# A change to a kernel

A Trainium2 kernel in raw Bass. Each change is traced through the code before it is run; then its result is given, and at the end why.

## The inputs

From the reference program:

~~~python
D_MODEL = 1024
BATCH = 1
SEQ = 512
DEPTH = 2
D_MIX = D_MODEL
W_CONV = D_MIX // 4
W_GLA = D_MIX // 4
W_MLA = D_MIX // 4
W_CFM = D_MIX // 4
SC_WIDTH = 3
GLA_HEADS = 4
GLA_DV = W_GLA // GLA_HEADS
GLA_DK = GLA_DV // 2
GLA_LOWRANK = 16
GLA_TAU = 16.0
GLA_CHUNK = 64
MLA_HEADS = 4
MLA_V_DIM = W_MLA // MLA_HEADS
MLA_NOPE = 64
MLA_ROPE = 32
MLA_Q_RANK = 256
MLA_KV_RANK = 128
ROPE_BASE = 10000.0
Q_BLOCK = 128
CFM_WIDTH = 31
D_FF = 2816
FFN_CONV_WIDTH = 3
DN_ALPHA = (2.0 * DEPTH) ** 0.25
DN_BETA = (8.0 * DEPTH) ** -0.25
EPS = 1e-5
SPLIT_SIZES = (
    W_CONV, W_CONV, W_CONV,
    GLA_HEADS * GLA_DK, GLA_HEADS * GLA_DK, W_GLA, W_GLA,
    GLA_LOWRANK, GLA_LOWRANK,
    MLA_Q_RANK, MLA_KV_RANK, MLA_ROPE,
    2 * W_CFM,
)
D_IN = sum(SPLIT_SIZES)
DEPTH_2 = 1
CTX_LEN = 256
GRID_W = 64
MIX_W = 2 * D_MODEL
SSD_HEADDIM = 64
SSD_W = 3 * MIX_W // 4
SSD_HEADS = SSD_W // SSD_HEADDIM
SSD_GROUPS = 4
SSD_HPG = SSD_HEADS // SSD_GROUPS
SSD_STATE = 128
def setup_inputs(seed=0):
    out = dict(first_inputs(seed))
    for name, value in second_inputs(seed + 1).items():
        if name != "x":
            out[name + "_2"] = value
    return out
def setup_inputs(seed=0):
    import zlib
    import numpy as np
    out = dict(_drawn_inputs(seed))
    spreads = {}
    factors = {'b_gla_a': 8.0,
     'g_gla_head': 6.704,
     'g_mla_q': 6.305,
     'g_mla_kv': 4.272,
     'g_cfm_ln': 5.17,
     'b_cfm_ln': 4.92,
     'g_branch': 3.417,
     'ctx_2': 7.158,
     'c_ctx_2': 8.0,
     'b_mod_2': 2.88,
     'norm1_w_2': 5.312,
     'norm2_w_2': 3.384,
     'conv_b_2': 21.996,
     'd_skip_2': 35.232,
     'ssd_norm_w_2': 6.205,
     'pool_scale_2': 2.799,
     'router_b_2': 6.975,
     'b1_2': 24.877,
     'b2_2': 64.0,
     'final_norm_w_2': 8.148}
    for name, (base, spread) in spreads.items():
        noise = np.random.default_rng([zlib.crc32(name.encode()), seed]).standard_normal(out[name].shape)
        drawn = base * np.exp(spread * noise) if base else spread * noise
        out[name] = jnp.asarray(drawn.astype(out[name].dtype))
    for name, factor in factors.items():
        out[name] = (out[name] * factor).astype(out[name].dtype)
    return out
~~~

## The kernel

This version passes the check below. Parts that the changes do not touch are left out, as marked.

~~~python
from contextlib import ExitStack
import numpy as np
import concourse.bass as bass
from concourse import mybir
P = 128
T = 512
TB = T // P
D = 1024
KD = D // P
DEPTH = 2
D_FF = 2816
KF = D_FF // P
HEADS = 4
DK = 32
DV = 64
NOPE = 64
ROPE = 32
MIX = 256
SUB = 16
NSUB = P // SUB
CFM_TAPS = 31
FFN_TAPS = 3
GLA_TAU = 16.0
GRID_W = 64
GRID_ROWS = T // GRID_W
POOL_WINDOWS = (2, 4, 8, 16)
POOL_PAD = max(POOL_WINDOWS) // 2
CTX = 256
CB = CTX // P
NB = TB + CB
GROUPS = 4
HPG = 6
SSD_HEADS = GROUPS * HPG
HEAD_W = 64
SSD_W = SSD_HEADS * HEAD_W
GW = HPG * HEAD_W
XC = SSD_W // P
SSD_TAPS = 5
DT_W = 2 * SSD_HEADS
EXPERTS = 32
TOP_K = 4
SPLITS = 6
MOE_TILES = 3 * KD
NSPLIT = 3
ACT_SLOTS = 9
ROWS_X = 2 * T
NO_LOGIT = -3e38
# ... lines 48 to 53 stand in the diff
EPS2 = 1e-6
RING = 8
TILE = 1024
TWO_PI = 2.0 * np.pi
WORK = 26016
ROUNDER = float(1.5 * 2 ** 23)
F32 = mybir.dt.float32
F32R = mybir.dt.float32r
I32 = mybir.dt.int32
ALU = mybir.AluOpType
ACT = mybir.ActivationFunctionType
AX = mybir.AxisListType.X
COMMON_COLS = [("ln_in_g", 8), ("ln_in_b", 8)]
LAYER_COLS = [("sc_w", 6), ("gla_b", 2), ("gla_head_g", 2), ("mla_q_g", 2), ("mla_kv_g", 1), ("cfm_w", 62),
              ("cfm_g", 2), ("cfm_b", 2), ("branch_g", 8), ("ln1_g", 8), ("ln1_b", 8),
              ("ffn_w", 3 * 2 * KF), ("ln2_g", 8), ("ln2_b", 8)]
BLOCK2_COLS = [("cond", 16), ("b_mod", 48), ("norm1_w", 8), ("norm2_w", 8), ("final_w", 8),
               ("conv_w", SSD_TAPS * (XC + 2 * GROUPS)), ("conv_b", XC + 2 * GROUPS), ("ssd_norm_w", XC), ("pool_scale", 4)]
ROWS = [("dt_bias", DT_W), ("a_log", DT_W), ("d_skip", SSD_HEADS), ("router_b", EXPERTS)]
CONST_COLS = [("ident", P), ("ones", P), ("ones_d", P), ("ones_mix", P), ("heads64", P), ("upto", P), ("after", P),
              ("inv_freq", 1), ("eps", 1), ("sin_sign", 1), ("eps2", 1), ("before", P), ("from", P), ("pool_share", len(POOL_WINDOWS) * GRID_W)]
def offsets(spec, start=0):
    out, at = {}, start
    for name, n in spec:
        out[name] = (at, n)
        at += n
    return out, at
COMMON_AT, at_ = offsets(COMMON_COLS)
LAYER_AT, LAYER_N = offsets(LAYER_COLS)
BLOCK2_AT, BLOCK2_N = offsets(BLOCK2_COLS, at_ + DEPTH * LAYER_N)
NCOLS = BLOCK2_N
ROW_AT, NROWS = offsets(ROWS)
CONST_AT, NCONST = offsets(CONST_COLS)
PROJ = ["a0", "a1", "gate0", "gate1", "misc", "ckv", "cq0", "cq1", "q", "k",
# ... lines 88 to 93 left out
class Count:
# ... lines 95 to 98 left out
    def up(self, *names):
        self.n += 1
        for name in names:
            self.note(*name)
        return 1
    def all_but(self, last):
        return max(self.n - last, 0)
    def close(self):
        self.found[("per_turn", self.key)] = (self.key, self.n)
def build(nc, io, marks, found):
    with ExitStack() as ctx:
        def sb(name, shape, dt=F32):
            return ctx.enter_context(nc.sbuf_tensor("sb_" + name, shape, dt))
        def sem(name):
            return ctx.enter_context(nc.semaphore(name))
        pe_done, act_done, dve_done = sem("pe_done"), sem("act_done"), sem("dve_done")
        moe_pe_done, moe_act_done, moe_dve_done = sem("moe_pe_done"), sem("moe_act_done"), sem("moe_dve_done")
# ... lines 116 to 125 left out
        s_lo = sem("weight_lo_made")
        s_freed = sem("weight_parts_used")
# ... lines 128 to 136 left out
        s_tile = [sem(f"weight_slot{r}_loaded") for r in range(RING)]
        bank_pairs = [ctx.enter_context(nc.psum_tensor(f"bank{i}", [P, 1024], F32)) for i in range(4)]
        banks = [bank_pairs[i // 2][:, i % 2 * 512:(i % 2 + 1) * 512] for i in range(8)]
# ... lines 140 to 144 left out
        ring = sb("ring", [P, RING, TILE])
# ... lines 146 to 162 left out
        def const(name):
            a, n = CONST_AT[name]
            return consts[:, a:a + n]
        def col(l, name, i=0):
            a = COMMON_AT[name][0] if l is None else at_ + l * LAYER_N + LAYER_AT[name][0]
# ... lines 168 to 243 left out
        probe = sb("probe", [P, 1])
# ... lines 245 to 277 left out
        picks = parts("picks", TB * EXPERTS, 4)[:].rearrange("p (b e) c -> p b e c", e=EXPERTS)
# ... lines 279 to 289 left out
        g_part, sig = region(D // 2), region(D // 2)
        u_part = rows(2, D // 2)
        biases_raw = work[:, raw_at:raw_at + 3 * D]
        idents = region(EXPERTS)
# ... lines 294 to 303 left out
        logits = rows(TB, EXPERTS + TOP_K)
        marked = rows(TB, EXPERTS + TOP_K)
        top8, sought = rows(TB, 8), rows(TB, 8)
        chosen, gate, rank = rows(TB, EXPERTS), rows(TB, EXPERTS), rows(TB, EXPERTS)
        gate_sum = region(TB)
        n_blk, blk_end, above = region(EXPERTS), region(EXPERTS), region(EXPERTS)
        of_block = region(EXPERTS)
# ... lines 311 to 313 left out
        table = rows(4, MAX_BLOCKS + 1).bitcast(I32)
        block = ctx.enter_context(nc.Block())
        def blocks_but_last(eng):
            return eng.value_load(table[0:1, 2, 0:1], min_val=EXPERTS - 1, max_val=MAX_BLOCKS - 1)
        def when(*name):
            return marks[name][1] if marks is not None else 1
        def reached(*name):
            return (sems[marks[name][0]], marks[name][1]) if marks is not None else (pe_done, 1)
        def in_turn(i, *name, more=True, back=0):
            key, count = marks[("moe" if more or back else "moe_last",) + name] if marks is not None else ("pe", 1)
            return i * per_turn(key) + (per_turn(key) * (1 - back) + count)
        def own_turn(i, did):
            return i * per_turn(did.key) + (per_turn(did.key) + did.n)
        def per_turn(key):
            return marks[("per_turn", key)][1] if marks is not None else 64
        def tile_at(n):
            return marks[("tile", n)][1] if marks is not None else n
        def bank_of(*name):
            return banks[marks[("bank",) + name][1] if marks is not None else 0]
        @block.sync
        def _(sp):
            sp.dma_start(consts[:], io["consts"]).then_inc(s_const, 16)
            for i in range(4):
                sp.dma_start(xT[:, 2 * i:2 * i + 2, :],
                             io["x"].rearrange("p (k t) -> p k t", t=T)[:, 2 * i:2 * i + 2, :]).then_inc(s_x[i], 16)
            sp.dma_start(cols[:], io["cols"]).then_inc(s_in, 16)
            sp.dma_start(pos_i[64:128, :], io["positions"].to_broadcast([64, T])).then_inc(s_pos, 16)
            sp.dma_start(rows_sb[:], io["rows"].to_broadcast([P, NROWS])).then_inc(s_pos, 16)
            n_tiles = io["wstream"].shape[0]
            for n in range(n_tiles):
                if n >= RING:
                    sp.wait_ge(s_used, n + 1 - RING)
                sp.dma_start(ring[:, n % RING, :], io["wstream"][tile_at(n)]).then_inc(s_tile[n % RING], 16)
                if n == RING + 1:
                    sp.wait_ge(dve_done, when("zeros"))
                    zeros = padc[:].rearrange("p a t -> p (a t)")[:, 0:D]
                    sp.dma_start(x_rows[T:, :].rearrange("(g p) d -> p g d", p=P),
                                 zeros.unsqueeze(1).to_broadcast([P, ROWS_X // P - TB, D])).then_inc(s_zero, 16)
            def load(e, t, signal, count):
                if t < 2 * KD:
                    src = io["w1"][bass.ds(e * KD + t % KD, 1)].rearrange("a p n -> p (a n)")
                    src = src[:, t // KD * TILE:(t // KD + 1) * TILE]
                else:
                    src = io["w2"][bass.ds(e * KD + t - 2 * KD, 1)].rearrange("a p n -> p (a n)")
                sp.wait_ge(signal, count)
                sp.dma_start(ring[:, t % RING, :], src).then_inc(s_tile[t % RING], 16)
            for t in range(RING):
                load(0, t, s_used, n_tiles + t + 1 - RING)
# ... lines 362 to 379 stand in the diff
            sp.wait_ge(dve_done, when("normed", ("final",), KD - 1))
            sp.dma_start(io["out"].rearrange("p (k t) -> p k t", t=T), xT[:]).then_inc(s_out, 16)
            sp.wait_ge(s_out, 16)
        @block.gpsimd
        def _(pool):
            pool.wait_ge(pe_done, when("full", "proj", 0, "cq1"))
            pool.dma_start(y_rows.rearrange("(g p) d -> p g d", p=P),
                           padc[:].rearrange("p a t -> p (a t)")[:, 0:D].unsqueeze(1).to_broadcast(
                               [P, ROWS_X // P, D])).then_inc(s_put, 16)
            did = Count("pool", found)
            for l in range(DEPTH):
                pool.wait_ge(dve_done, when("query", l, HEADS - 1))
                nc.gpsimd.memset(qdiag, 0.0).then_inc(pool_done, did.up(("qdiag_zero", l)))
            pool.wait_ge(pe_done, when("full", "up", DEPTH - 1, KF - 1, 1))
            pool.dma_start(hc, io["ctx"].rearrange("p (k t) -> p k t", t=CTX)).then_inc(s_ctx, 16)
            pool.wait_ge(act_done, when("norm_out", ("ln2", DEPTH - 1), KD - 1))
            pool.dma_start(residual.rearrange("p (k t) -> p k t", t=T), hT[:]).then_inc(s_res, 16)
            pool.wait_ge(s_res, 16)
            pool.wait_ge(dve_done, when("gated", Z_BESIDE - 1))
            pool.dma_start(hT[:], residual.rearrange("p (k t) -> p k t", t=T)).then_inc(s_res, 16)
            pool.wait_ge(pe_done, when("full", "yt", MIXED_ORDER[-1]))
            pool.dma_start(iota, io["iota"]).then_inc(s_iota, 16)
            for half in range(2):
                for at, name, n in ((0, "b1", 2 * D), (2 * D, "b2", D)):
                    pool.dma_start(biases_raw[half * 32:half * 32 + 32, at:at + n], io[name]).then_inc(s_bias, 16)
            nc.gpsimd.iota(slot_row, pattern=[[P, TB]], base=T, channel_multiplier=1,
                           allow_small_or_imprecise_dtypes=True).then_inc(pool_done, did.up())
            nc.gpsimd.iota(token_row, pattern=[[P, TB]], base=-T, channel_multiplier=1,
                           allow_small_or_imprecise_dtypes=True).then_inc(pool_done, did.up(("token_row",)))
            pool.wait_ge(pool_done, did.n)
            for i in range(P // EXPERTS):
                r = slice(i * EXPERTS, (i + 1) * EXPERTS)
                nc.gpsimd.tensor_copy(idents[r, :], const("ident")[r, r]).then_inc(pool_done, did.up(("idents",)))
# ... lines 413 to 416 left out
            def gather():
                nc.gpsimd.indirect_dma_start(out=block_rows, out_offset=None, in_=x_rows[:, :],
                    in_offset=bass.IndirectOffsetOnAxis(ap=idx_next, axis=0)).then_inc(s_got, 16)
            pool.wait_ge(dve_done, when("table"))
# ... lines 421 to 425 left out
            def pick_slots(turn_did, mark, j, e):
                nc.gpsimd.tensor_copy(slots, iota[:, bass.ds(j * P, P)]).then_inc(mark, turn_did.up())
                nc.gpsimd.tensor_copy(rank_e.unsqueeze(2), rank[:, :, bass.ds(e, 1)]).then_inc(mark, turn_did.up())
                nc.gpsimd.tensor_copy(picks_e[:], picks[:, :, bass.ds(e, 1), :].bitcast(F32).rearrange(
                    "p b e c -> p b (e c)")).then_inc(mark, turn_did.up())
            def block_of(i, ahead):
                e = pool.value_load(table[0:1, 0, bass.ds(i + ahead, 1)], min_val=0, max_val=EXPERTS - 1)
                return e, pool.value_load(table[0:1, 1, bass.ds(i + ahead, 1)], min_val=0, max_val=TB - 1)
# ... lines 434 to 449 left out
            def route(i, more):
                turn_did = Count("pool", found, ("moe" if more else "moe_last",))
# ... lines 452 to 454 left out
                if more:
# ... lines 456 to 458 left out
                    pool.wait_ge(moe_act_done, in_turn(i, "meta_kept", more=more))
                    nc.gpsimd.tensor_tensor(row_next, meta[:, 0:1], slot_row[:, bass.ds(j, 1)],
# ... lines 461 to 465 left out
                    after(turn_did, 2, (moe_pool_done, own_turn(i, turn_did)), (moe_pe_done, in_turn(i, "x_t", 1, back=1)))
# ... lines 467 to 472 left out
                    pool.wait_ge(moe_pe_done, in_turn(i, "y_bias", more=more))
                    nc.gpsimd.tensor_copy(sel, idents[:, bass.ds(e, 1)].to_broadcast([P, P])).then_inc(
                        moe_pool_done, turn_did.up(("sel",)))
                    after(turn_did, 3, (moe_pool_done, own_turn(i, turn_did)), (moe_act_done, in_turn(i, "y_kept", 1,
                        more=more)))
                    nc.gpsimd.indirect_dma_start(out=y_rows[:, :], out_offset=bass.IndirectOffsetOnAxis(ap=idx_cur,
                        axis=0), in_=y_slot, in_offset=None, compute_op=ALU.add).then_inc(s_put, 16)
                    turn_did.close()
            last = blocks_but_last(pool)
            with pool.Fori(0, last) as i:
                route(i, True)
            route(last, False)
        @block.tensor
        def _(pe):
# ... lines 487 to 489 left out
            def bank(*name):
                b = state["job"] % 8
                state["job"] += 1
                if holder[b] is not None:
# ... lines 494 to 504 left out
            def loaded(index):
# ... lines 506 to 508 left out
                pe.wait_ge(s_tile[n % RING], 16 * (n // RING + 1))
                return ring[:, n % RING, :]
# ... lines 511 to 515 left out
            def modulation(c):
                out = bank("mod_rows", c)
                pe.wait_ge(act_done, when("csil"))
                first = state["tile"] % RING
                for j in range(4):
                    loaded(MOD_AT + 4 * c + j)
                whole = min(4, RING - first)
# ... lines 523 to 553 left out
            def norm(tag, src, at, n, ones, center=True, width=T):
                if center and tag[0] == "in":
                    out = bank("mean", tag)
                    for k in range(n):
                        pe.wait_ge(s_x[k // 2], 16)
                        mm(out[:], ones, src[:, k, :], k == 0, k == n - 1, *(("mean", tag) if k == n - 1 else ()))
                if center and tag[0] == "cfm":
                    pe.wait_ge(dve_done, when("norm_in", tag))
                    chunks(("mean", tag), lambda k: ones, lambda k: src[:, k, :], n)
                chunks(("var", tag), lambda k: ones, lambda k: squares(width)[:, at + k, :], n, width=width,
# ... lines 564 to 588 left out
            ident, ones, ones_mix, ones_d = const("ident"), const("ones"), const("ones_mix"), const("ones_d")
            norm(("in",), xT, 0, KD, ones_d)
            for l in range(DEPTH):
# ... lines 592 to 595 left out
                norm(("kv", l), sq, 0, 1, ones, center=False)
# ... lines 597 to 680 left out
                for c in range(2):
                    norm(("gla", l, c), sq, c, 1, const("heads64"), center=False)
# ... lines 683 to 738 left out
                def up(t, c, v):
                    hi, lo = split_tile(t)
                    pe.wait_ge(dve_done, when("w_lo", l, t))
                    out = bank("up", l, c, v)
                    for k in range(KD):
                        three(out, hi, lo, h_hi, h_lo, k, k, k == 0, k == KD - 1,
                              *(("up", l, c, v) if k == KD - 1 else ()))
                    did.note("split_used", l, t)
                    used()
                def down(t, p, m):
# ... lines 749 to 751 left out
                    for c in range(8 * p, min(8 * p + 8, KF)):
                        if m == 0:
                            pe.wait_ge(dve_done, when("act_ff", l, c))
                        last = c in (8 * p + 7, KF - 1)
                        three(out, hi, lo, act_hi_ff, act_lo_ff, c % 8, c % ACT_SLOTS, c == 8 * p, last,
                              *(("down", l, p, m) if last else ()))
# ... lines 758 to 827 left out
            for b in range(NB):
                for d, tri in enumerate((const("upto"), const("from"))):
# ... lines 830 to 832 left out
            mm(bank("total")[:, 0:NB * DT_W], ones, la.rearrange("p b n -> p (b n)"), True, True, "total")
# ... lines 834 to 838 left out
            for s, (d, kind, b) in enumerate(SCAN):
                if kind == "c" and s in POOL_BEFORE:
                    pool_projection(POOL_BEFORE[s])
                if kind == "x":
# ... lines 843 to 850 left out
                    def segments(g):
                        pe.wait_ge(dve_done, when("seg_in", s, g))
                        for half in range(2):
                            mm(bank("seg", s, g, half)[:, 0:GW], const(("after", "before")[d]),
# ... lines 855 to 880 left out
            def bank_in(b, *name):
                if holder[b] is not None:
# ... lines 883 to 907 left out
            def out2_products(half, outs, j, i):
# ... lines 909 to 914 left out
                last = i == MIXED - 1
                mm(outs[j][:], hi, mixed_hi[k], i == 0, False)
                mm(outs[j][:], lo, mixed_hi[k], False, False)
                mm(outs[j][:], hi, mixed_lo[k], False, last,
                   *(("out2", 4 * half + j) if last else ("out2_used", n) if j == 3 else ()))
# ... lines 920 to 950 left out
            columns(("router",), w, lambda k: xT[:, k, :], EXPERTS, T, ("norm_out", ("x2",)))
# ... lines 952 to 958 left out
            for b in range(TB):
                mm(out[:, b * EXPERTS:(b + 1) * EXPERTS], logits_t[:, b * P:(b + 1) * P], idents, True, True,
# ... lines 961 to 970 left out
            for b in range(TB + 1):
                for c in range(min(b + 1, TB)):
                    mm(out[:, b * EXPERTS:(b + 1) * EXPERTS], const("before") if c == b else ones, chosen[:, c, :],
                       c == 0, c == min(b, TB - 1), *(("rank",) if (b, c) == (TB, TB - 1) else ()))
            assert state["stream"] == io["wstream"].shape[0] - PAD_TILES
            for b in range(8):
                if holder[b] is not None:
# ... lines 978 to 1012 left out
            pe.wait_ge(dve_done, when("table"))
# ... lines 1014 to 1016 left out
            def expert_block(i, more):
                turn_did = Count("pe", found, ("moe" if more else "moe_last",))
# ... lines 1019 to 1023 left out
                def product(t, left_hi, left_lo, out, k):
                    pe.wait_ge(s_lo, i * MOE_TILES + (t + 1))
# ... lines 1026 to 1030 left out
                    ins.then_inc(s_freed, 1)
                def act_turned(half):
                    pe.wait_ge(moe_dve_done, in_turn(i, "act", half, more=more))
# ... lines 1034 to 1037 left out
                pe.wait_ge(moe_dve_done, in_turn(i, "xg_kept", 1, back=1))
                pe.wait_ge(moe_pool_done, in_turn(i, "sel", back=1))
# ... lines 1040 to 1042 left out
                if more:
                    pe.wait_ge(moe_pool_done, in_turn(i, "pick", back=1))
# ... lines 1045 to 1050 left out
                pe.wait_ge(moe_act_done, in_turn(i, "y_kept", 1, back=1))
                bias(banks[4:6], 2 * D).then_inc(moe_pe_done, turn_did.up(("y_bias",)))
                pe.wait_ge(moe_dve_done, in_turn(i, "act_lo", 0, more=more))
                for k in range(3):
                    product(2 * KD + k, act_hi, act_lo, banks[4:6], k)
                if more:
                    pe.wait_ge(moe_act_done, in_turn(i, "meta_kept", more=more))
                act_turned(1)
                if more:
# ... lines 1060 to 1062 left out
                if more:
                    x_turned(1).then_inc(moe_pe_done, turn_did.up(("x_t", 1)))
                pe.wait_ge(moe_dve_done, in_turn(i, "act_lo", 1, more=more))
                for k in range(4, KD):
                    product(2 * KD + k, act_hi, act_lo, banks[4:6], k)
                if more:
                    turn_did.close()
            last = blocks_but_last(pe)
            with pe.Fori(0, last) as i:
                expert_block(i, True)
            expert_block(last, False)
            pe.wait_ge(dve_done, when("last_rows"))
            state["job"] = 0
            for m in range(KD):
                out = bank("sums", m)
                if m % 4 == 0:
                    pe.wait_ge(moe_act_done, in_turn(last, "y_kept", m // 4, more=False))
# ... lines 1080 to 1090 left out
        def _(act):
            did = Count("act", found)
            norms = []
            def deviation(tag, eps="eps", width=T, scale=1.0, out=None):
                if out is None:
# ... lines 1096 to 1099 left out
                nc.scalar.activation(probe[0:1, :], const("ones")[0:1, 0:1], ACT.Sqrt).then_inc(act_done, did.up())
                act.wait_ge(pe_done, when("full", "var", tag))
                act.wait_ge(act_done, did.n)
                nc.scalar.activation(out, bank_of("var", tag)[:, 0:width], ACT.Sqrt, bias=const(eps),
                    scale=scale).then_inc(act_done, did.up(("free", "var", tag), ("deviation", tag)))
# ... lines 1105 to 1127 left out
            for l in range(DEPTH):
# ... lines 1129 to 1142 left out
                deviation(("kv", l), scale=1.0 / P)
                deviation(("q", l))
                keep("a1"), keep("gate0", ACT.Sigmoid), keep("gate1", ACT.Sigmoid)
# ... lines 1146 to 1156 left out
                scale = (NOPE + ROPE) ** -0.5
# ... lines 1158 to 1176 left out
                keep("q", scale=DK ** -0.5)
                for i in range(HEADS * TB):
# ... lines 1179 to 1182 left out
                    nc.scalar.activation(score[:, i % 2, :], bank_of("score", l, i)[:], ACT.Copy,
                        scale=scale).then_inc(act_done, did.up(("free", "score", l, i), ("score_kept", l, i)))
# ... lines 1185 to 1192 left out
                    if i == DECAY_STEP + 1:
                        for d in range(2):
                            act.wait_ge(dve_done, when("la_abs", l, d))
                            nc.scalar.activation(e_la[:, d, :], e_la[:, d, :], ACT.Exp, scale=-1.0).then_inc(act_done,
                                did.up())
                        for d in range(2):
                            act.wait_ge(act_done, did.all_but(1))
                            nc.scalar.activation(e_la[:, d, :], e_la[:, d, :], ACT.Ln, bias=const("ones")[:,
# ... lines 1201 to 1207 left out
                for j in range(TB):
                    for d in range(2):
                        act.wait_ge(dve_done, when("kdec_arg", l, j, d))
                        nc.scalar.activation(kdec[:, d], kdec[:, d], ACT.Exp, scale=-1.0).then_inc(act_done,
                            did.up(("kdec_exp", l, j, d)))
                    for d in range(2):
                        if 0 < (TB - 1 - j, j)[d]:
# ... lines 1215 to 1219 left out
                            nc.scalar.activation(khat[:, d, j % 2, :], cpos[:, d, j * P:(j + 1) * P], ACT.Exp,
                                bias=cpos[:, d, a:a + 1], scale=-1.0).then_inc(act_done, did.up())
# ... lines 1222 to 1270 left out
                def round_tile_ff(t):
                    n = when("split", l, t)
                    act.wait_ge(s_tile[n % RING], 16 * (n // RING + 1))
                    act.wait_ge(pe_done, when("split_used", l, t - NSPLIT) if t >= NSPLIT else when("full", "var", ("ln1", l)))
                    nc.scalar.activation(split_hi[t % NSPLIT], ring[:, n % RING, :], ACT.Copy).then_inc(act_done,
# ... lines 1276 to 1387 left out
            nc.scalar.activation(dt[:], dt[:], ACT.Exp, scale=-1.0).then_inc(act_done, did.up())
            act.wait_ge(act_done, did.n)
            nc.scalar.activation(dt[:], dt[:], ACT.Ln, bias=const("ones")[:, 0:1]).then_inc(act_done,
# ... lines 1391 to 1416 left out
            for s, (d, kind, b) in enumerate(SCAN):
                if s in POOL_BEFORE:
                    pool_out(POOL_BEFORE[s])
                if kind == "x":
# ... lines 1421 to 1426 left out
                    for g in range(GROUPS):
                        if g >= 2:
                            act.wait_ge(pe_done, when("full", "yd", s, g - 2))
                        elif SCAN_BEFORE_X[s] is not None:
# ... lines 1431 to 1461 left out
            nc.scalar.activation(rs_tok[:], sumsq[:], ACT.Sqrt, bias=const("eps2"),
                scale=1.0 / SSD_W).then_inc(act_done, did.up(("tok_dev",)))
            def round_out2(n):
                half, i = divmod(n, MIXED)
                k, first = MIXED_ORDER[i], when("out2_tiles", half, i // 8)
                for j in range(4):
                    act.wait_ge(s_tile[(first + j) % RING], 16 * ((first + j) // RING + 1))
                if n >= 3:
                    act.wait_ge(pe_done, when("out2_used", n - 3))
                r = first % RING
                nc.scalar.activation(out2_hi[n % 3].rearrange("p (j m) -> p j m", m=P),
                    ring[:, r:r + 4, k % 8 * P:(k % 8 + 1) * P], ACT.Copy).then_inc(act_done, did.up(("out2_hi", n)))
            def round_mixed(i):
                k = MIXED_ORDER[i]
                name, scale = (("poolw", k - XC), col2("pool_scale", k - XC)) if k >= XC else (("yt", k),
                    col2("ssd_norm_w", k))
                act.wait_ge(pe_done, when("full", *name))
                nc.scalar.activation(mixed_hi[k], bank_of(*name)[:], ACT.Copy, scale=scale).then_inc(act_done,
# ... lines 1480 to 1502 left out
                square_out(k)
            deviation(("x2",), "eps2")
            shifted(("x2",), xT, xT, KD, lambda k: modv[:, 3 * KD + k, 0:1])
            for b in range(TB):
                if b == TB // 2:
                    act.wait_ge(dve_done, when("logits_less_max"))
                    act.wait_ge(act_done, did.n)
                    nc.scalar.activation(gate, gate, ACT.Exp).then_inc(act_done, did.up(("gate_exp",)))
                for half in range(2):
                    act.wait_ge(pe_done, when("full", "h2t", b, half))
                    act.wait_ge(act_done, did.n)
                    nc.scalar.activation(h2[:, b, half * 512:(half + 1) * 512], bank_of("h2t", b, half),
                        ACT.Copy).then_inc(act_done, did.up(("h2_row", b, half), ("free", "h2t", b, half)))
            n_tiles = io["wstream"].shape[0]
            by_slot = lambda b: banks[b].rearrange("p (k s) -> p k s", s=P)
            def round_tile(i, t):
                act.wait_ge(s_tile[t % RING], i * (16 * MOE_TILES // RING) + 16 * (n_tiles // RING + t // RING + 1))
                if t >= SPLITS:
                    act.wait_ge(s_freed, i * MOE_TILES + (t + 1 - SPLITS))
                nc.scalar.activation(w_hi[t % SPLITS], ring[:, t % RING, :], ACT.Copy).then_inc(s_hi, 1)
            act.wait_ge(pe_done, when("full", "h2t", TB - 1, 1))
            act.wait_ge(dve_done, when("normed_all", ("x2",)))
            for t in range(SPLITS):
                act.wait_ge(s_tile[t % RING], 16 * (n_tiles // RING + t // RING + 1))
                nc.scalar.activation(w_hi[t % SPLITS], ring[:, t % RING, :], ACT.Copy).then_inc(s_hi, 1)
            for half in range(2):
                act.wait_ge(pe_done, when("first_x_t", half))
                nc.scalar.activation(xg_hi[:, 4 * half:4 * half + 4, :], by_slot((6, 0)[half]),
                    ACT.Copy).then_inc(act_done, did.up(("first_xg_hi", half)))
            act.wait_ge(pe_done, when("first_meta"))
            nc.scalar.activation(meta, banks[7][:, 0:4], ACT.Copy).then_inc(act_done, did.up(("first_meta_kept",)))
            act.wait_ge(dve_done, when("table"))
            act.wait_ge(pool_done, when("first_route"))
# ... lines 1536 to 1548 stand in the diff
                if more:
                    act.wait_ge(moe_pe_done, in_turn(i, "meta", more=more))
                    nc.scalar.activation(meta, banks[7][:, 0:4], ACT.Copy).then_inc(moe_act_done,
                        turn_did.up(("meta_kept",)))
                for t in range(KD + SPLITS - 1, KD + SPLITS + 2):
                    round_tile(i, t)
                round_act(0)
                for t in range(KD + SPLITS + 2, 2 * KD + SPLITS - 1):
                    round_tile(i, t)
                sigmoid(1)
                for t in range(2 * KD + SPLITS - 1, MOE_TILES):
                    round_tile(i, t)
                round_act(1)
                if more:
                    for half in range(2):
                        act.wait_ge(moe_pe_done, in_turn(i, "x_t", half, more=more))
                        nc.scalar.activation(xg_hi[:, 4 * half:4 * half + 4, :], by_slot((6, 0)[half]),
                            ACT.Copy).then_inc(moe_act_done, turn_did.up(("xg_hi", half)))
                    for t in range(MOE_TILES, MOE_TILES + SPLITS):
                        round_tile(i, t)
                act.wait_ge(s_freed, i * MOE_TILES + MOE_TILES)
                act.wait_ge(moe_pool_done, in_turn(i, "gate_cur", more=more))
                act.wait_ge(s_put, i * 16 + 16)
                for n in range(2):
                    nc.scalar.activation(y_slot[:, n * 512:(n + 1) * 512], banks[4 + n], ACT.Copy,
                        scale=gate_cur).then_inc(moe_act_done, turn_did.up(("y_kept", n)))
                if more:
                    turn_did.close()
            last = blocks_but_last(act)
            with act.Fori(0, last) as i:
                expert_block(i, True)
            expert_block(last, False)
            for k in range(KD):
                act.wait_ge(dve_done, when("summed", k))
# ... lines 1583 to 1586 left out
        def _(dve):
# ... lines 1588 to 1597 left out
            def inverse(tag, width=T, out=None):
                if out is None:
# ... lines 1600 to 1648 left out
            nc.vector.tensor_scalar(ang, ang, const("inv_freq")[both, :], None, ALU.mult).then_inc(dve_done, did.up())
# ... lines 1650 to 1679 left out
            nc.vector.tensor_scalar(sin_t[both, :], sin_t[both, :], const("sin_sign")[both, :], None,
                ALU.mult).then_inc(dve_done, did.up())
            for l in range(DEPTH):
# ... lines 1683 to 1727 left out
                one = const("ones")[:, 0:1]
# ... lines 1729 to 1811 left out
                for j in range(TB):
# ... lines 1813 to 1843 left out
                    for d, mask in enumerate((const("upto"), const("after"))):
# ... lines 1845 to 1891 left out
                def rest_of_tile_ff(t):
                    n = when("split", l, t)
                    dve.wait_ge(act_done, when("w_hi", l, t))
                    nc.vector.tensor_tensor(split_lo[t % NSPLIT], ring[:, n % RING, :], split_hi[t % NSPLIT].bitcast(F32),
# ... lines 1896 to 2028 left out
            for s, (d, kind, b) in enumerate(SCAN):
# ... lines 2030 to 2045 left out
                else:
                    mask = const(("upto", "from")[d])
# ... lines 2048 to 2132 left out
            def pool_window(g):
# ... lines 2134 to 2148 left out
                share = const("pool_share")[:, g * GRID_W:(g + 1) * GRID_W].unsqueeze(1).to_broadcast([P, GRID_ROWS, GRID_W])
# ... lines 2150 to 2163 left out
            def rest_of_out2(n):
                half, i = divmod(n, MIXED)
                k, first = MIXED_ORDER[i], when("out2_tiles", half, i // 8)
                r = first % RING
# ... lines 2168 to 2172 left out
            def rest_of_mixed(i):
                k = MIXED_ORDER[i]
                name, scale = (("poolw", k - XC), col2("pool_scale", k - XC)) if k >= XC else (("yt", k),
                    col2("ssd_norm_w", k))
                dve.wait_ge(act_done, when("mixed_hi", k))
                nc.vector.scalar_tensor_tensor(out=mixed_lo[k], in0=bank_of(*name)[:], scalar=scale,
# ... lines 2179 to 2214 left out
            nc.vector.memset(logits[:, :, EXPERTS:], NO_LOGIT).then_inc(dve_done, did.up())
# ... lines 2216 to 2222 left out
            nc.vector.tensor_tensor(logits[:, :, 0:EXPERTS], bank_of("logits")[:,
                0:TB * EXPERTS].rearrange("p (b e) -> p b e", e=EXPERTS),
                row("router_b").unsqueeze(1).to_broadcast([P, TB, EXPERTS]), ALU.add).then_inc(dve_done,
                did.up(("free", "logits")))
            for b in range(TB):
                dve.wait_ge(dve_done, did.n)
                nc.vector.max(top8[:, b, :], logits[:, b, 0:EXPERTS]).then_inc(dve_done, did.up())
# ... lines 2230 to 2232 left out
                nc.vector.tensor_scalar(gate[:, b, :], logits[:, b, 0:EXPERTS], top8[:, b, 0:1], None,
# ... lines 2234 to 2238 left out
            nc.vector.tensor_scalar(chosen, marked[:, :, 0:EXPERTS], PICKED, None, ALU.is_equal).then_inc(dve_done,
# ... lines 2240 to 2248 left out
            nc.vector.tensor_tensor(gate, gate, gate_sum.unsqueeze(2).to_broadcast([P, TB, EXPERTS]),
# ... lines 2250 to 2253 left out
            nc.vector.scalar_tensor_tensor(out=rank, in0=src[:, 0:TB * EXPERTS].rearrange("p (b e) -> p b e",
                e=EXPERTS), scalar=1.0, in1=chosen, op0=ALU.add, op1=ALU.mult).then_inc(dve_done, did.up())
# ... lines 2256 to 2262 left out
            count = src[:, TB * EXPERTS:(TB + 1) * EXPERTS]
# ... lines 2264 to 2272 left out
            one = const("ones")[:, 0:1]
            dve.wait_ge(pool_done, when("token_row"))
            nc.vector.tensor_tensor_scan(blk_end, one.to_broadcast([P, EXPERTS]), n_blk, float(T), ALU.mult,
# ... lines 2276 to 2287 left out
            nc.vector.tensor_scalar(tab[:, 0:1], tab[:, 0:1], EXPERTS - 1.0, None, ALU.min).then_inc(dve_done, did.up())
            dve.wait_ge(dve_done, did.n)
            nc.vector.tensor_scalar(tab[:, 1:2], tab[:, 1:2], -float(T), TB - 1.0, ALU.add, ALU.min).then_inc(dve_done,
                did.up(("block_table",)))
            nc.vector.tensor_scalar(table_f[r, 2, :], blk_end[r, EXPERTS - 1:EXPERTS].to_broadcast([1,
# ... lines 2293 to 2296 left out
            nc.vector.scalar_tensor_tensor(out=picks[:, :, :, 0], in0=rank, scalar=-1.0,
                in1=token_row.unsqueeze(2).to_broadcast([P, TB, EXPERTS]), op0=ALU.mult, op1=ALU.add).then_inc(dve_done,
# ... lines 2299 to 2301 left out
            nc.vector.tensor_tensor(picks[:, :, :, 2], gate, picks[:, :, :, 1].bitcast(F32), ALU.subtract).then_inc(
                dve_done, did.up())
            dve.wait_ge(dve_done, did.n)
            nc.vector.tensor_copy(picks_e_first, picks[:, :, 0, :].bitcast(F32)).then_inc(dve_done, did.up(("picks_e",)))
            dve.wait_ge(pe_done, when("table_turned"))
            for i in range(2):
                nc.vector.tensor_copy(table_f[r, i, :], banks[5][r, i * P:i * P + MAX_BLOCKS + 1]).then_inc(dve_done, did.up())
            dve.wait_ge(dve_done, did.n)
            for primed, key in ((moe_pe_done, "pe"), (moe_act_done, "act"), (moe_dve_done, "dve"),
                                (moe_pool_done, "pool")):
                nc.vector.memset(above[:, 0:1], 0.0).then_inc(primed, per_turn(key))
                dve.wait_ge(primed, per_turn(key))
            nc.vector.tensor_copy(table[r], table_f[r]).then_inc(dve_done, did.up(("table",)))
            dve.wait_ge(dve_done, did.n)
            by_slot = lambda b: banks[b].rearrange("p (k s) -> p k s", s=P)
            def rest_of_tile(i, t):
                dve.wait_ge(s_hi, i * MOE_TILES + (t + 1))
                nc.vector.tensor_tensor(w_lo[t % SPLITS], ring[:, t % RING, :], w_hi[t % SPLITS].bitcast(F32),
                                        ALU.subtract).then_inc(s_lo, 1)
            def rest_of_first_tile(t):
                dve.wait_ge(s_hi, t + 1)
                nc.vector.tensor_tensor(w_lo[t % SPLITS], ring[:, t % RING, :], w_hi[t % SPLITS].bitcast(F32),
                                        ALU.subtract).then_inc(s_lo, 1)
            for t in range(SPLITS // 2):
                rest_of_first_tile(t)
            for half in range(2):
                c = slice(4 * half, 4 * half + 4)
                dve.wait_ge(act_done, when("first_xg_hi", half))
                nc.vector.tensor_tensor(xg_lo[:, c, :], by_slot((6, 0)[half]), xg_hi[:, c, :].bitcast(F32),
                    ALU.subtract).then_inc(dve_done, did.up(("first_xg_kept",)))
            for t in range(SPLITS // 2, SPLITS):
                rest_of_first_tile(t)
            def expert_block(i, more):
                turn_did = Count("dve", found, ("moe" if more else "moe_last",))
                def swiglu(half):
                    pairs = bank_pairs[half][:].rearrange("p (n two) -> p n two", two=2)
                    u = u_part[:, half, :]
                    dve.wait_ge(s_freed, i * MOE_TILES + (half + 1) * KD)
                    nc.vector.tensor_scalar(g_part, pairs[:, :, 0], SWIGLU_LIMIT, None, ALU.min).then_inc(moe_dve_done,
                        turn_did.up(("g_part", half)))
                    nc.vector.tensor_scalar(u, pairs[:, :, 1], SWIGLU_LIMIT, -SWIGLU_LIMIT, ALU.min,
                        ALU.max).then_inc(moe_dve_done, turn_did.up())
                    dve.wait_ge(moe_dve_done, own_turn(i, turn_did))
                    nc.vector.scalar_tensor_tensor(out=u, in0=u, scalar=1.0, in1=g_part, op0=ALU.add,
# ... lines 2346 to 2352 stand in the diff
                    nc.vector.tensor_tensor(act_lo[:, c, :], by_slot(6 + half), act_hi[:, c, :].bitcast(F32),
                        ALU.subtract).then_inc(moe_dve_done, turn_did.up(("act_lo", half)))
                for t in range(SPLITS, KD + SPLITS - 1):
                    rest_of_tile(i, t)
                swiglu(0)
                for t in range(KD + SPLITS - 1, KD + SPLITS + 2):
                    rest_of_tile(i, t)
                rest_of_act(0)
                for t in range(KD + SPLITS + 2, 2 * KD + SPLITS - 1):
                    rest_of_tile(i, t)
                swiglu(1)
                for t in range(2 * KD + SPLITS - 1, 2 * KD + SPLITS + 1):
                    rest_of_tile(i, t)
                rest_of_act(1)
                rest_of_tile(i, 2 * KD + SPLITS + 1)
                if more:
                    for half in range(2):
                        c = slice(4 * half, 4 * half + 4)
                        dve.wait_ge(moe_act_done, in_turn(i, "xg_hi", half, more=more))
                        nc.vector.tensor_tensor(xg_lo[:, c, :], by_slot((6, 0)[half]), xg_hi[:, c, :].bitcast(F32),
                            ALU.subtract).then_inc(moe_dve_done, turn_did.up(("xg_kept", half)))
                    for t in range(MOE_TILES, MOE_TILES + SPLITS):
                        rest_of_tile(i, t)
                    dve.wait_ge(moe_dve_done, own_turn(i, turn_did))
                    turn_did.close()
            last = blocks_but_last(dve)
            with dve.Fori(0, last) as i:
                expert_block(i, True)
            expert_block(last, False)
            dve.wait_ge(moe_pool_done, in_turn(last, "gate_cur", more=False))
            nc.vector.tensor_scalar(last_rows, iota, row_next, None, ALU.is_equal).then_inc(dve_done,
                did.up(("last_rows",)))
            for m in range(KD):
# ... lines 2386 to 2390 left out
MIXED = XC + 4
# ... lines 2392 to 2421 left out
def _parts():
    out, left = [], TWO_PI
    for bits in (10, 11, 24):
        e = np.floor(np.log2(left))
        unit = 2.0 ** (e + 1 - bits)
        part = np.floor(left / unit) * unit if bits < 24 else float(np.float32(left))
        out.append(float(part))
# ... lines 2429 to 2433 left out
def _cols(a):
    return np.ascontiguousarray(a.reshape(-1, P).T)
# ... lines 2436 to 2438 left out
def _tiles(w):
    k, m = w.shape[0] // P, w.shape[1] // P
    full = -(-k // 8) * 8
    out = np.zeros((m, full // 8, P, 8, P), w.dtype)
# ... lines 2443 to 2446 left out
def layer_tiles(inp, l):
    w = inp["w_in"][l]
    zeros = lambda n: np.zeros((D, n), w.dtype)
# ... lines 2450 to 2455 left out
    cut["misc"] = np.concatenate([cut["ga"], zeros(32), kr, kr[:, 16:], kr[:, :16]], 1)
# ... lines 2457 to 2462 left out
    uq = np.concatenate([uq, uq[..., 80:96], uq[..., 64:80]], 3).transpose(1, 0, 2, 3).reshape(1, P, TILE)
    ukv = inp["w_mla_ukv"][l].reshape(P, HEADS, 2, 64).transpose(0, 2, 1, 3).reshape(P, 512)
    up = np.zeros((P, 512), w.dtype)
    up[0:16, 0:128] = inp["w_gla_a_up"][l, 0]
    up[16:32, 128:256] = inp["w_gla_a_up"][l, 1]
    out += [uq, np.concatenate([ukv, up], 1)[None], _tiles(inp["w_out"][l])]
    ff = _tiles(inp["w_ffn_up"][l])
    out.append(np.stack([ff[:KF], ff[KF:]], 1).reshape(2 * KF, P, TILE))
    out.append(_tiles(inp["w_ffn_down"][l]))
    return out
def constants():
    f = np.float32
    t = np.arange(P)
    out = {"ident": np.eye(P), "ones": np.ones((P, P)), "ones_d": np.full((P, P), 1 / D),
           "ones_mix": np.full((P, P), 1 / MIX),
           "heads64": (t[:, None] // 64 == t[None] // 64) / 64, "upto": t[:, None] <= t[None],
           "after": t[:, None] > t[None], "eps2": np.full((P, 1), EPS2), "before": t[:, None] < t[None],
           "from": t[:, None] >= t[None], "eps": np.full((P, 1), EPS)}
    inv = f(10000.0) ** (-np.arange(0, ROPE, 2, dtype=f) / f(ROPE))
    out["inv_freq"] = inv[t % 16][:, None]
    out["sin_sign"] = np.where(t % 32 < 16, -1.0, 1.0)[:, None]
    share = []
    for w in POOL_WINDOWS:
        s = np.arange(GRID_W)
        share.append(f(1) / (np.clip(s + w - w // 2, 0, GRID_W) - np.clip(s - w // 2, 0, GRID_W)).astype(f))
    out["pool_share"] = np.tile(np.concatenate(share), (P, 1))
    return np.concatenate([out[n].astype(f) for n, _ in CONST_COLS], 1)
def block2_tiles(inp):
    w = inp["w_in_2"][0]
    xbc, dtw, z, pool = w[:, :2560], w[:, 2560:2608], w[:, 2608:4144], w[:, 4144:]
    dtw = np.concatenate([dtw, np.zeros((D, P - DT_W), w.dtype)], 1)
    z = z.reshape(4, 2, P, 3, 512).transpose(3, 0, 2, 1, 4).reshape(12, P, TILE)
    pw = np.concatenate([inp["pool_w_2"][0].transpose(1, 0, 2).reshape(P, 512), np.zeros((P, 512), w.dtype)], 1)
    router = np.concatenate([inp["router_w_2"][0], np.zeros((D, P - EXPERTS), w.dtype)], 1)
    return [_tiles(inp["w_mod_2"][0]), _tiles(dtw), _tiles(xbc), z, _tiles(pool), pw[None], _tiles(inp["w_out_2"][0]), _tiles(router)]
def layout(inputs):
    inp = {k: np.asarray(v) for k, v in inputs.items()}
# ... lines 2500 to 2506 left out
    cond = np.stack([inp["c_2"][0], inp["c_ctx_2"]], 1).reshape(KD, P, 2).transpose(1, 0, 2).reshape(P, 16)
# ... lines 2508 to 2512 left out
    tiles.append(np.zeros((-n % RING, P, TILE), np.float32))
    return {"x": np.ascontiguousarray(inp["x"][0].T.reshape(KD, P, T).transpose(1, 0, 2).reshape(P, KD * T)),
            "positions": inp["positions"], "cols": np.concatenate(cols, 1), "consts": constants(),
            "wstream": np.concatenate(tiles, 0), "iota": np.tile(np.arange(T, dtype=np.float32), (P, 1)),
            "w1": inp["w1_2"].reshape(EXPERTS * KD, P, 2 * D), "w2": inp["w2_2"].reshape(EXPERTS * KD, P, D),
            "b1": inp["b1_2"].reshape(EXPERTS, 2 * D), "b2": inp["b2_2"].reshape(EXPERTS, D),
            "rows": np.concatenate([r.reshape(1, -1) for r in rows], 1),
            "ctx": np.ascontiguousarray(inp["ctx_2"][0].T.reshape(KD, P, CTX).transpose(1, 0, 2).reshape(P, KD * CTX))}
def kernel(**inputs):
# ... lines 2522 to 2535 left out
    return np.ascontiguousarray(out.reshape(P, KD, T).transpose(2, 1, 0).reshape(1, T, D))
~~~

## The check

Each version is built for the chip and then run in the instruction-level simulator with its race detector on. The run must end, and the outputs must be finite and agree with the reference within bounds. A version can fail by a data race, a semaphore race, a deadlock, NaN or inf, wrong values, a read of memory that it has not written, or a refusal by the build. The simulator fills memory that was never written with NaN and refuses most reads of bytes that still belong to an earlier tile.

## Change 1, to the kernel above

~~~diff
--- before.py
+++ after.py
@@ -48,6 +48,7 @@
 PICKED = 3e38
 SWIGLU_ALPHA = 1.702
 SWIGLU_LIMIT = 7.0
+SIGMOID_LIMIT = float(1.0 / (1.0 + np.exp(-SWIGLU_ALPHA * SWIGLU_LIMIT)))
 MAX_BLOCKS = T * TOP_K // P + EXPERTS
 ALPHA = (2.0 * DEPTH) ** 0.25
 EPS = 1e-5
@@ -362,18 +363,14 @@
             for b in range(TB):
                 sp.wait_ge(act_done, when("h2_row", b, 1))
             sp.dma_start(x_rows[0:T, :].rearrange("(b p) d -> p b d", p=P), h2[:]).then_inc(s_rows, 16)
+            for t in range(RING, MOE_TILES):
+                load(0, t, s_lo, t + 1 - RING)
             sp.wait_ge(dve_done, when("table"))
-            def loads(i, e_next):
-                e = sp.value_load(table[0:1, 0, bass.ds(i, 1)], min_val=0, max_val=EXPERTS - 1)
-                for t in range(RING, MOE_TILES):
-                    load(e, t, s_lo, i * MOE_TILES + (t + 1 - RING))
-                if e_next is not None:
-                    for t in range(RING):
-                        load(e_next, t, s_lo, i * MOE_TILES + (MOE_TILES + t + 1 - RING))
             last = blocks_but_last(sp)
             with sp.Fori(0, last) as i:
-                loads(i, sp.value_load(table[0:1, 0, bass.ds(i + 1, 1)], min_val=0, max_val=EXPERTS - 1))
-            loads(last, None)
+                e = sp.value_load(table[0:1, 0, bass.ds(i + 1, 1)], min_val=0, max_val=EXPERTS - 1)
+                for t in range(MOE_TILES):
+                    load(e, t, s_lo, i * MOE_TILES + (MOE_TILES + t + 1 - RING))
             sp.wait_ge(s_put, last * 16 + 16)
             for b in range(TB):
                 sp.dma_start(h2[:, b, :], y_rows[b * P:(b + 1) * P, :]).then_inc(s_sum, 16)
@@ -1536,13 +1533,16 @@
             def expert_block(i, more):
                 turn_did = Count("act", found, ("moe" if more else "moe_last",))
                 def sigmoid(half):
-                    act.wait_ge(moe_dve_done, in_turn(i, "g_part", half, more=more))
-                    nc.scalar.activation(sig, g_part, ACT.Sigmoid, scale=SWIGLU_ALPHA).then_inc(moe_act_done,
-                        turn_did.up(("sig", half)))
+                    act.wait_ge(moe_dve_done, in_turn(i, "act", 1, back=1) if half == 0 else in_turn(i, "act", 0, more=more))
+                    act.wait_ge(s_freed, i * MOE_TILES + (half + 1) * KD)
+                    nc.scalar.activation(sig, bank_pairs[half][:].rearrange("p (n two) -> p n two", two=2)[:, :, 0],
+                        ACT.Sigmoid, scale=SWIGLU_ALPHA).then_inc(moe_act_done, turn_did.up(("sig", half)))
                 def round_act(half):
                     act.wait_ge(moe_pe_done, in_turn(i, "act_t", half, more=more))
                     nc.scalar.activation(act_hi[:, 4 * half:4 * half + 4, :], by_slot(6 + half),
                         ACT.Copy).then_inc(moe_act_done, turn_did.up(("act_hi", half)))
+                nc.scalar.activation(probe[0:1, :], const("ones")[0:1, 0:1], ACT.Sigmoid).then_inc(moe_act_done,
+                    turn_did.up())
                 for t in range(SPLITS, KD + SPLITS - 1):
                     round_tile(i, t)
                 sigmoid(0)
@@ -2346,7 +2346,8 @@
                         op1=ALU.mult).then_inc(moe_dve_done, turn_did.up())
                     dve.wait_ge(moe_dve_done, own_turn(i, turn_did))
                     dve.wait_ge(moe_act_done, in_turn(i, "sig", half, more=more))
-                    nc.vector.tensor_tensor(u, u, sig, ALU.mult).then_inc(moe_dve_done, turn_did.up(("act", half)))
+                    nc.vector.scalar_tensor_tensor(out=u, in0=sig, scalar=SIGMOID_LIMIT, in1=u, op0=ALU.min,
+                        op1=ALU.mult).then_inc(moe_dve_done, turn_did.up(("act", half)))
                 def rest_of_act(half):
                     c = slice(4 * half, 4 * half + 4)
                     dve.wait_ge(moe_act_done, in_turn(i, "act_hi", half, more=more))
~~~

### Trace

1. The hunks in order.
   - Constants: adds `SIGMOID_LIMIT`, a Python float equal to sigmoid(1.702 * 7).
   - Sync queue: `load(0, t, s_lo, t + 1 - RING)` for t = 8..23 moves before the table wait. The loop body becomes 24 loads of expert `table[0, i + 1]`, and the tail call goes. It touches `ring`, `s_lo` and `s_tile`.
   - Scalar engine: `sigmoid` reads PSUM pair `half` instead of `g_part`, with waits on `moe_dve_done` and `s_freed`. A one-element Sigmoid into `probe` is added per block, counted on `moe_act_done`.
   - Vector engine: the last product becomes `scalar_tensor_tensor`, min then mult, over `sig` and `u`.

2. Do the sync loads keep their order and counts? Before, block 0 loaded t = 8..23 with s_lo targets 1..16, and then the next expert's t = 0..7 with targets 17..24. Now the first 16 loads have targets 1..16. Loop trip i = 0 starts at 0 + 24 + 0 + 1 - 8 = 17 and ends at t = 23 with 40. Trip 1 starts at 41. A middle trip, i = 15, runs 377..400. The last trip, i = last-1, ends at last*24 + 16, where the old `loads(last, None)` ended. Total loads are 24*(last+1), as before, and slot t % 8 is aligned because 24 is a multiple of 8. The count closes.

3. Is block 0 always expert 0? Its first eight tiles were already fetched by `load(0, t, s_used, ...)`, so a different table[0,0] would have mixed two experts' weights. `min_val=EXPERTS - 1` on the last block index says there are at least 32 blocks, with MAX_BLOCKS = 16 + 32 = 48, which fits one block or more for every expert. Expert 0 in entry 0 follows from that arrangement. The line that computes `n_blk` is left out. Index `i + 1` reaches last at most, which is inside the table.

4. Can the early loads block the sync queue? t = 8 needs s_lo 1, and t = 13 needs 6. The vector engine supplies these six in `rest_of_first_tile`, after it has written the table. t = 14 needs 7, from `rest_of_tile(0, 6)`, whose source is ring slot 6, already loaded before this loop. The hidden-row store `x_rows[0:T]` is issued before these loads, so the gather's source is not delayed. The table does not depend on any of loads 8..23. The wait `sp.wait_ge(dve_done, when("table"))` still precedes both `blocks_but_last(sp)` and the in-loop value_load. No cycle arises.

5. Is a ring slot overwritten under a reader? A load of t waits for s_lo of tile t-8. The vector subtraction that raises s_lo first waits `s_hi`, so the scalar copy out of the slot is finished too. This is closed for block 0 and for later trips.

6. Can `sig` be overwritten while the vector engine reads it? For half 0 the wait is `in_turn(i, "act", 1, back=1)`. At i = 0 it equals count("act",1), at most per_turn, and the priming memset has already raised that much. At i = 1 it is per_turn + count, exactly the previous turn's last read of `sig`. For the last block `back=1` selects the "moe" marks, correct because the preceding turn was a loop turn. For half 1, `in_turn(i, "act", 0, more=more)` orders it after the half 0 product. No hazard remains on `sig`.

7. Are the PSUM values complete when the scalar engine reads them? `act.wait_ge(s_freed, i * MOE_TILES + (half + 1) * KD)` asks for 8 or 16 in block 0, the same threshold the vector engine uses before reading the same pair. `ins.then_inc(s_freed, 1)` is on the product's matmul, and the Trainium skill's TensorE page states that matmuls complete in program order. Pair 0 is banks 0 and 1, and pair 1 is banks 2 and 3.

8. Could the tensor engine overwrite a pair before the scalar read ends? Bank 0 is next written by `x_turned(1)`, after `act_turned(1)` waits for ("act", 1). Vector product 0 waited `in_turn(i, "sig", 0)`, so the scalar read of pair 0 precedes it. Product 1 waited for sig 1. The next block's products follow `in_turn(i, "xg_kept", 1, back=1)`, later still on the vector engine. The final sums wait for `last_rows`, after both. All write-after-read edges are present through the vector engine.

9. What of both engines reading the pair together? `tensor_scalar(g_part, pairs[:, :, 0], ...)` and the new activation become ready at the same s_freed value, in the same banks and partitions. In the old code the scalar engine read the SBUF copy, so this overlap is new. The Trainium skill's PSUM page says that on silicon even a ScalarE read with a VectorE read in one bank and quadrant raises PSUM_COLLISION and can return wrong data. As a memory-order matter, two reads have no hazard. Whether the simulator reports read against read is not shown by these lines. This stays an open risk.

10. Do the scalar waits deadlock? Before sigmoid(0), the scalar engine rounds tiles up to 12, so products 0..7 have their high parts, and the vector engine likewise makes low parts up to 12 before swiglu(0). Before sigmoid(1), tiles up to 20 are rounded, the last needing s_freed 15. Products 8..15 depend on none of sig 1. ("act", 0) needs sig 0, issued earlier. The later blocks repeat with +24. No cycle appears.

11. Does the added `probe` activation disturb counts or race? `turn_did.up()` raises per_turn("act") by one, and both the primed amount and every target take that from `marks`. For block 0 it follows the table wait, after priming. Its input is `const("ones")`, loaded at the start. Its write in trip i-1 precedes sig 0 on `moe_act_done`. The vector engine waits for sig 0, and the scalar engine then waits for ("act", 0), so the next trip's write is ordered. The earlier deviation write is ordered by `act.wait_ge(act_done, did.n)`.

12. Is `g_part` still safe? Only the vector engine uses it now. The product reading it is completed by the `own_turn` wait before the final product, so the half 1 write follows the read.

13. Are the values and operands right? The sigmoid is monotonic, so min(sigmoid(1.702 g), sigmoid(11.914)) equals sigmoid(1.702 min(g, 7)). `u` already holds (u + 1) * min(g, 7), so min then mult gives the old product. Saturation at large g stays finite and is clipped, and very negative g was allowed before. `sig`, `u` and the stride-2 view are all [128, 512] fp32. The scalar engine may read PSUM, and the vector op has both inputs in SBUF with all 128 partitions.

14. Weighing: counts, reuse edges and arithmetic close. The riskiest access is the scalar read of `bank_pairs[half]`. Its data is closed by the s_freed wait, and its reuse by the sig-to-act-to-tensor chain. The concurrent read by the vector engine is the one remaining possibility, of a bank conflict. The forecast is a pass with that reservation.

Verdict before the run: it passes the check (chance of passing: 77 in 100).

### Result

The version failed with a data race.

~~~text
PsumBankConflict: PSUM bank conflict (core 0): Activation READ(bank0) and the earlier DVE READ(bank0) both use PSUM bank 0, partitions 0-31, and nothing orders them: the earlier instruction is DVE instruction #1838 and engine Activation is only synchronized with DVE instructions through #1831.
Prior Instruction I-17972 : DVE TensorScalarPtr out=[dt.float32@sb_work_set+19600:[[26016, 128], [1, 512]]] in=[dt.float32@bank0_set+1:[[1024, 128], [2, 512]], 7, -7] op0=AluOpType.min reverse0=False op1=AluOpType.max reverse1=False apply_transpose=False is_tensor_scalar_addr=False is_scalar_tensor_tensor=False is_tensor_tensor_scan=False negate_second_output=False  update:S[moe_dve_done]++1
Current Instruction I-13244 : ACT Activation wait:S[weight_parts_used]>=R[Activation_tmp_13241] out=[dt.float32@sb_work_set+19088:[[26016, 128], [1, 512]]] in=[dt.float32@bank0_set:[[1024, 128], [2, 512]], 0, 1.702, 0] func=ActivationFunctionType.Sigmoid  update:S[moe_act_done]++1
~~~

## Trying a fix

Step 9 found it: Activation I-13244 and DVE I-17972 both read bank 0, partitions 0-31, released alike by `s_freed`; Activation knows DVE through #1831, not #1838. The repair must order the reads. Moving only DVE behind `sig` keeps the direct PSUM sigmoid, for both halves.

~~~diff
--- before.py
+++ after.py
@@ -2338,4 +2338,5 @@
                     u = u_part[:, half, :]
                     dve.wait_ge(s_freed, i * MOE_TILES + (half + 1) * KD)
+                    dve.wait_ge(moe_act_done, in_turn(i, "sig", half, more=more))
                     nc.vector.tensor_scalar(g_part, pairs[:, :, 0], SWIGLU_LIMIT, None, ALU.min).then_inc(moe_dve_done,
                         turn_did.up(("g_part", half)))
~~~

Both vector reads of each pair now follow the completed scalar read. No cycle arises: `sigmoid(0)` needs only the previous block's products, and `sigmoid(1)` needs `("act", 0)`, both earlier on the vector queue. No count changes, and the later `sig` wait becomes redundant. The remaining risk is a second fault behind the first, in the early loads or the uncoupled `probe` activation; their orders appear closed, so a pass is likely. Chance of passing: 88 in 100.

The patched version passed the check.

The run confirms that no race or wrong value is left under this check; the patched version was not run on a chip. The wait cures the overlap: both vector reads of a pair now follow its Sigmoid and no longer run beside it. "`sigmoid(0)` needs only the previous block's products" is false: it also waits for `s_freed` at `i * MOE_TILES + KD`. At the start of `swiglu`, the kept `s_freed` wait is redundant too, since `sig` implies it.

## Why change 1 failed

The rule is that two engines may not use one PSUM bank and quadrant unless something orders them, reads included. It comes from the message and from the Trainium skill's PSUM page, which measured such reads raising `PSUM_COLLISION`, mostly with wrong data. Before the change, the vector engine alone read the products in the pair, and the Sigmoid read `g_part` in SBUF. A chip run of the failing version would likely be harmed when the reads overlap; not run.

The trace in hindsight. Step 9 found the fault and cited the page that calls read against read a collision. It then left this as "an open risk", on the ground that the printed lines do not show whether the simulator reports two reads. The cited statement was enough to weigh it as a fault, because no wait between the engines covers the two reads. Step 14 named it the one remaining possibility and still forecast a pass.

Step 9 also says "In the old code the scalar engine read the SBUF copy" but does not draw the consequence: the removed `in_turn(i, "g_part", half, more=more)` wait was the edge from the vector engine's first pair read to the Sigmoid. That wait alone would not have been enough: it does not cover the second read, of `pairs[:, :, 1]`, which is the one that the message names.

Step 8 holds for reuse by the tensor engine only; it says nothing of the two readers. The counts of steps 2 and 4 recheck correctly.

To carry over. When a change moves an engine's operand from an SBUF copy to the PSUM bank itself, look for a semaphore edge against every other engine's access to that bank and quadrant, reads included, and treat two engines that reach the same bank and quadrant as a conflict when they share only a release threshold and nothing orders one after the other.
